# A change to a kernel

A Trainium2 kernel in raw Bass. Each change is traced through the code before it is run; then its result is given, and at the end why.

## The inputs

From the reference program:

~~~python
D_MODEL = 1024
BATCH = 1
SEQ = 512
DEPTH = 1
D_MIX = D_MODEL
HEAD_SIZE = 64
RWKV_DIM = D_MIX // 2
RWKV_HEADS = RWKV_DIM // HEAD_SIZE
POOL_DIM = D_MIX - RWKV_DIM
POOL_WINDOWS = (2, 4, 8, 16)
POOL_GROUPS = len(POOL_WINDOWS)
POOL_GROUP_DIM = POOL_DIM // POOL_GROUPS
DECAY_LORA = max(32, int(round(1.8 * D_MODEL ** 0.5 / 32)) * 32)
AAA_LORA = max(32, int(round(1.8 * D_MODEL ** 0.5 / 32)) * 32)
GATE_LORA = max(32, int(round(0.6 * D_MODEL ** 0.8 / 32)) * 32)
N_DIR = 2
RWKV_IN = 3 * RWKV_DIM + N_DIR * DECAY_LORA + N_DIR * AAA_LORA + GATE_LORA
D_IN = RWKV_IN + POOL_DIM
RWKV_SPLITS = (RWKV_DIM, 2 * RWKV_DIM, 3 * RWKV_DIM,
               3 * RWKV_DIM + N_DIR * DECAY_LORA,
               3 * RWKV_DIM + N_DIR * DECAY_LORA + N_DIR * AAA_LORA)
GN_EPS = 64e-5
RMS_EPS = 1e-5
N_KEYS = 128
N_EXPERTS = N_KEYS * N_KEYS
PEER_HEADS = 8
PEER_TOPK = 16
PEER_QDIM = 256
PEER_KHALF = PEER_QDIM // 2
PEER_BLOCK = 128
DEPTH_2 = 2
CHUNK = 64
def setup_inputs(seed=0):
    out = dict(first_inputs(seed))
    for name, value in second_inputs(seed + 1).items():
        if name != "x":
            out[name + "_2"] = value
    return out
def setup_inputs(seed=0):
    import zlib
    import numpy as np
    out = dict(_drawn_inputs(seed))
    spreads = {}
    factors = {'mem_norm_2': 8.0,
     'gla_gate_b_2': 3.506,
     'gla_out_norm_2': 13.565,
     'mem_qk_norm_2': 8.0,
     'conv_b_2': 2.848}
    for name, (base, spread) in spreads.items():
        noise = np.random.default_rng([zlib.crc32(name.encode()), seed]).standard_normal(out[name].shape)
        drawn = base * np.exp(spread * noise) if base else spread * noise
        out[name] = __import__('jax').numpy.asarray(drawn.astype(out[name].dtype))
    for name, factor in factors.items():
        out[name] = (out[name] * factor).astype(out[name].dtype)
    return out
~~~

## The kernel

This version passes the check below. Parts that the changes do not touch are left out, as marked.

~~~python
from contextlib import ExitStack
import concourse.bass as bass
from concourse import mybir
F32 = mybir.dt.float32
BF16 = mybir.dt.bfloat16
U32 = mybir.dt.uint32
I32 = mybir.dt.int32
ALU = mybir.AluOpType
ACT = mybir.ActivationFunctionType
AX = mybir.AxisListType.X
P = 128
ALIGN = 256
S = 512
ST = S // P
# ... lines 15 to 18 left out
RT = RW // P
LORA = 64
GATE = 160
POOL_WINDOWS = (2, 4, 8, 16)
# ... lines 23 to 32 left out
MEM = 256
MT = MEM // P
MEM_HEADS = 4
DH = 6
GH = 4
GK = 96
# ... lines 39 to 58 left out
class Chip:
    def __init__(self):
        self.taken, self.apart = [], []
    def semaphore(self, nc, name):
        self.taken.append(nc.alloc_semaphore(name=name))
        return self.taken[-1]
def out_ahead(nc, c, name, w, k_tiles):
    taken, c.taken = c.taken, []
    stream = out_stream(nc, c, name, w, k_tiles, 2, places(c.h, 4 * S, 2) + [None, None])
    c.apart, c.taken = c.taken, taken
    return stream
def clear_semaphores(nc, c):
    nc.clear_and_free_semaphores(c.taken)
    nc.all_engine_barrier()
    c.taken, c.apart = c.apart, []
# ... lines 74 to 112 left out
def refine_root(nc, dve, done, count, of, inv, t):
    for ins in (lambda: nc.vector.tensor_tensor(t, of, inv, ALU.mult),
                lambda: nc.vector.tensor_tensor(t, t, inv, ALU.mult),
                lambda: nc.vector.tensor_scalar(t, t, -0.5, 1.5, ALU.mult, ALU.add),
                lambda: nc.vector.tensor_tensor(inv, inv, t, ALU.mult)):
# ... lines 118 to 133 left out
class SplitWeights:
    RAW = 4
    def __init__(self, nc, c, ctx, name, w, per_piece, pieces, turn, width=P, raw=None, side=None, split=2, order=None):
# ... lines 137 to 141 left out
        self.raw = ring("raw", self.RAW) if raw is None else raw
# ... lines 143 to 178 left out
    def products(self, pe, i, b, out, x_high, x_low, rows=lambda k: P, ready=None):
        pe.wait_ge(self.low_made, i * self.turn + b + 1 + self.RAW)
        piece, s = b % self.pieces, b % self.SPLIT
        for k in range(self.per_piece):
            at = piece * self.per_piece + k
            r = slice(0, rows(at))
            if ready is not None:
# ... lines 186 to 196 left out
class LateNorm:
    def __init__(self, nc, c, name, sq, total, log, inv=None, eps=EPS, refined=False, before=None):
        ctx = self.room = ExitStack() if before is None else before.room
# ... lines 200 to 203 left out
        self.nc, self.c, self.gain, self.eps, self.refined = nc, c, name, eps, refined
        self.sq, self.total, self.log = sq, total, log
        if before is None:
# ... lines 207 to 213 left out
        self.inv = sb("inv", [P, S])[:, :] if inv is None else inv
        self.bias_set, self.high_made, self.low_made = sem("bias_set"), sem("high_made"), sem("low_made")
        self.squared, self.added, self.summed, self.rooted = sem("squared"), sem("added"), sem("summed"), sem("rooted")
# ... lines 217 to 220 left out
    def part_high(self, dve, k):
        self.nc.vector.tensor_scalar(self.high[:, k, :].bitcast(F32R), self.c.x[:, k, :], col(self.c, self.gain, k), None,
                                     ALU.mult).then_inc(self.high_made, 1)
    def part_low(self, dve, k):
        dve.wait_ge(self.high_made, k + 1)
        self.nc.vector.scalar_tensor_tensor(out=self.low[:, k, :].bitcast(F32R), in0=self.c.x[:, k, :], scalar=col(self.c, self.gain, k),
                                            in1=self.high[:, k, :], op0=ALU.mult, op1=ALU.subtract).then_inc(self.low_made, 1)
    def part_high_act(self, act, k):
        self.nc.scalar.activation(self.high[:, k, :].bitcast(F32R), self.c.x[:, k, :], ACT.Copy, scale=col(self.c, self.gain, k)).then_inc(self.high_made, 1)
    def square(self, act, k):
        if k >= 2:
            act.wait_ge(self.added, max(k - 2, 1))
        self.nc.scalar.activation(self.sq[:, k % 2, :], self.c.x[:, k, :], ACT.Square).then_inc(self.squared, 1)
    def add_square(self, dve, k):
        if k == 0:
            return
        dve.wait_ge(self.squared, k + 1)
        if k >= 2:
            dve.wait_ge(self.added, k - 1)
        before = self.total if k >= 2 else self.sq[:, 0, :]
        self.nc.vector.tensor_tensor(self.total, before, self.sq[:, k % 2, :], ALU.add).then_inc(self.added, 1)
    def sum(self, pe):
        pe.wait_ge(self.added, DT - 1)
        self.nc.tensor.matmul(self.ps[:, :], self.c.ones[:, :], self.total, start=True, stop=True).then_inc(self.summed, 1)
    def root(self, act):
        act.wait_ge(self.bias_set, 1)
        act.wait_ge(self.summed, 1)
        self.nc.scalar.activation(self.log, self.ps[:, :], ACT.Ln, scale=1.0 / D, bias=self.bias[:, 0:1]).then_inc(self.rooted, 1)
        act.wait_ge(self.rooted, 1)
        self.nc.scalar.activation(self.inv, self.log, ACT.Exp, scale=-0.5).then_inc(self.rooted, 1)
    def refine(self, dve):
        dve.wait_ge(self.rooted, 2)
        if self.refined:
            self.nc.vector.tensor_scalar(self.mean[:, :], self.ps[:, :], 1.0 / D, self.eps, ALU.mult, ALU.add).then_inc(self.refined_, 1)
            dve.wait_ge(self.refined_, 1)
            refine_root(self.nc, dve, self.refined_, 1, self.mean[:, :], self.inv, self.log)
# ... lines 257 to 305 left out
def residual_split(nc, c, name, stream, k_tiles, parts, high, low, begun=0, whole=None, rows=lambda k: P, late=None, following=None, ahead=0, store=None, shared=False):
# ... lines 307 to 310 left out
    with ExitStack() as ctx:
# ... lines 312 to 318 left out
        splits = following if following is not None and isinstance(following, SplitWeights) else None
        with nc.Block() as block:
            @block.sync
            def _(sp):
                for b in range(begun, pieces):
                    stream.load(sp, b)
                    if splits and b == pieces - 7:
                        if whole is not None:
# ... lines 327 to 334 left out
                elif following is not None:
                    for b in range(ahead):
                        following.load(sp, b)
                if store is not None:
# ... lines 339 to 350 left out
            if late or whole is not None:
                @block.scalar
                def _(act):
                    if whole is not None:
# ... lines 355 to 363 left out
            def _(dve):
                if late:
                    late.begin(dve)
                if whole is not None:
# ... lines 368 to 394 left out
            def _(pe):
# ... lines 396 to 401 left out
                for part, (k0, k1) in enumerate(spans):
                    for k in range(k0, k1):
                        if whole is not None:
# ... lines 405 to 455 left out
def feed_forward(nc, c, name, weights, down, late, conv, ff_high, ff_low, after=None, following=None, ahead=0, store=None):
# ... lines 457 to 461 left out
    with ExitStack() as ctx:
# ... lines 463 to 477 left out
        with nc.Block() as block:
            @block.sync
            def _(sp):
# ... lines 481 to 485 left out
                if following is not None:
# ... lines 487 to 490 left out
                if store is not None:
# ... lines 492 to 519 left out
            def _(act):
# ... lines 521 to 533 left out
                if after is not None:
# ... lines 535 to 539 left out
            def _(dve):
# ... lines 541 to 546 left out
                def turn_steps(i, first, last):
                    for s in range(slots):
# ... lines 549 to 554 left out
                        nc.vector.tensor_tensor(ps[s][:, :], ps[s][:, :], late.inv, ALU.mult).then_inc(scaled, 1)
# ... lines 556 to 574 left out
                if after is not None:
                    after.begin(dve)
                for j, (tile, part) in enumerate(down.order):
# ... lines 578 to 583 left out
                    if after is not None and tile < DT - 1:
# ... lines 585 to 615 left out
def mixer_in(nc, c, x_t, w, p_t, o, room, keep, pool_w, inv_count, tanh_w, ups):
# ... lines 617 to 622 left out
    with late.room, ExitStack() as ctx:
# ... lines 624 to 634 left out
        kept = c.semaphore(nc, "in_kept")
# ... lines 636 to 647 left out
        with nc.Block() as block:
            @block.sync
            def _(sp):
# ... lines 651 to 664 left out
                sp.wait_ge(late.summed, 1)
# ... lines 666 to 732 left out
            def _(dve):
# ... lines 734 to 776 left out
                for j, tile in enumerate(order):
                    i, s = j // slots, j % slots
                    weights.wait_tile(dve, i, s)
                    nc.vector.tensor_tensor(ps[s][:, :], ps[s][:, :], late.inv, ALU.mult).then_inc(scaled, 1)
# ... lines 781 to 918 left out
def mixer_gates(nc, c, p_t, tanh_w, ups, kk, lw, a, kd, gate, bonus, ahead):
    with ExitStack() as ctx:
# ... lines 921 to 925 left out
        length, inv = sb("length", [P, RT, S]), sb("inv", [P, RT, S])
        less_k_a = sb("less_k_a", [P, RT])
        sq, ksum = c.h[:, 0:RT, :], c.h[:, RT:2 * RT, :]
# ... lines 929 to 931 left out
        squared, length_summed, bounded, rooted = sem("squared"), sem("length_summed"), sem("bounded"), sem("rooted")
# ... lines 933 to 938 left out
        with nc.Block() as block:
            @block.scalar
            def _(act):
                def square(m):
                    nc.scalar.activation(sq[:, m, :], p_t[:, T_K + m, :], ACT.Square, scale=col(c, "k_k", m)).then_inc(squared, 1)
                def root(n):
                    act.wait_ge(bounded, 2 * n + 2)
                    nc.scalar.activation(half(inv, n), half(length, n), ACT.Ln).then_inc(rooted, 1)
                    act.wait_ge(rooted, 3 * n + 1)
                    nc.scalar.activation(half(inv, n), half(inv, n), ACT.Exp, scale=-0.5).then_inc(rooted, 1)
                    act.wait_ge(rooted, 3 * n + 2)
                    nc.scalar.activation(half(sq, n), half(inv, n), ACT.Square).then_inc(rooted, 1)
# ... lines 951 to 979 left out
            def _(pe):
                def length_of(m):
                    pe.wait_ge(squared, m + 1)
                    nc.tensor.matmul(pb[:, m, :], c.ones64[:, :], sq[:, m, :], start=True, stop=True).then_inc(length_summed, 1)
# ... lines 984 to 1012 left out
            def _(dve):
# ... lines 1014 to 1025 left out
                def refine(n):
                    t = half(sq, n)
                    dve.wait_ge(rooted, 3 * n + 3)
                    nc.vector.scalar_tensor_tensor(out=t, in0=half(length, n), scalar=-0.5, in1=t, op0=ALU.mult, op1=ALU.mult).then_inc(stepped, 1)
                    for m in (2 * n, 2 * n + 1):
                        nc.vector.scalar_tensor_tensor(out=kk[:, m, :], in0=p_t[:, T_K + m, :], scalar=col(c, "k_k", m), in1=inv[:, m, :],
# ... lines 1032 to 1056 left out
def norm_and_out(nc, c, name, forward, backward, gate, bonus, y_high, y_low, w_out, late, following):
# ... lines 1058 to 1062 left out
    with ExitStack() as ctx:
# ... lines 1064 to 1070 left out
        sq, log, inv, step = (sb(x, [P, 2, S]) for x in ("sq", "log", "inv", "step"))
# ... lines 1072 to 1074 left out
        eps_set, centre_made, centred, squared, spread, rooted = (
            sem(x) for x in ("eps_set", "centre_made", "centred", "squared", "spread", "rooted"))
# ... lines 1077 to 1080 left out
        with nc.Block() as block:
# ... lines 1082 to 1100 left out
            def _(pe):
# ... lines 1102 to 1106 left out
                def variance(m):
                    pe.wait_ge(squared, m + 1)
                    if m >= 2:
                        pe.wait_ge(refined, 3 * (m - 2) + 1)
                    nc.tensor.matmul(var[:, m % 2, :], c.ones64[:, :], sq[:, m % 2, :], start=True, stop=True).then_inc(spread, 1)
# ... lines 1112 to 1150 left out
            def _(act):
                def square(m):
# ... lines 1153 to 1155 left out
                    nc.scalar.activation(sq[:, m % 2, :], dev[:, m % 2, :], ACT.Square).then_inc(squared, 1)
                def root(m):
# ... lines 1158 to 1162 left out
                    nc.scalar.activation(inv[:, m % 2, :], log[:, m % 2, :], ACT.Exp, scale=-0.5).then_inc(rooted, 1)
                    act.wait_ge(rooted, 3 * m + 2)
                    nc.scalar.activation(sq[:, m % 2, :], inv[:, m % 2, :], ACT.Square).then_inc(rooted, 1)
# ... lines 1166 to 1190 left out
            def _(dve):
                def gate_dev(m):
                    dve.wait_ge(squared, m + 1)
                    nc.vector.scalar_tensor_tensor(out=gate[:, m, :], in0=dev[:, m % 2, :], scalar=col(c, "ln_w", m),
                                                   in1=gate[:, m, :], op0=ALU.mult, op1=ALU.mult).then_inc(dev_gated, 1)
                def refine(m):
                    r, t = inv[:, m % 2, :], step[:, m % 2, :]
                    dve.wait_ge(rooted, 3 * m + 3)
                    nc.vector.scalar_tensor_tensor(out=t, in0=var[:, m % 2, :], scalar=HEAD * GN_EPS, in1=sq[:, m % 2, :],
# ... lines 1200 to 1282 left out
        nothing = lambda at: None
# ... lines 1284 to 1575 left out
def peer_scores(nc, c, weights, late, keys_t, scores, topk, ahead):
# ... lines 1577 to 1579 left out
    with ExitStack() as ctx:
# ... lines 1581 to 1587 left out
        kept = c.semaphore(nc, "wq_kept")
# ... lines 1589 to 1592 left out
        with nc.Block() as block:
# ... lines 1594 to 1615 left out
            def _(dve):
# ... lines 1617 to 1624 left out
                for j in range(tiles):
# ... lines 1626 to 1630 left out
                    nc.vector.tensor_tensor(q[:, j % slots, :], ps[j % slots][:, :], late.inv, ALU.mult).then_inc(q_ready, 1)
                    k = j - first_unit
                    if 0 <= k < DT:
                        nc.vector.scalar_tensor_tensor(out=c.h[:, k, :], in0=c.x[:, k, :], scalar=col(c, "norm2", k), in1=late.inv,
# ... lines 1635 to 1763 left out
        both = best[:, :, :].rearrange("p (h a) k -> p h a k", a=2)
# ... lines 1765 to 1808 left out
def first_choice_and_memory(nc, c, a, topk, h_n, table, ahead):
    with ExitStack() as ctx:
# ... lines 1811 to 1814 left out
        sq = sb("sq", [P, DT, MEM])
        log = sb("log", [P, MEM])
        inv = sb("inv", [P, MEM])
# ... lines 1818 to 1822 left out
        key_sq, key_log, key_inv = ([sb(f"key_{x}{n}", [P, 2, MEM]) for n in range(2)] for x in ("sq", "log", "inv"))
# ... lines 1824 to 1833 left out
        squared, summed, logged, rooted = sem("squared"), sem("summed"), sem("logged"), sem("rooted")
        root_turned, root_kept = sem("root_turned"), sem("root_kept")
        key_done, key_copied, key_rooted, key_squared, key_summed, key_logged, key_raised, key_normed, key_kept = (
            sem(f"key_{x}") for x in ("done", "copied", "rooted", "squared", "summed", "logged", "raised", "normed", "kept"))
        value_done, value_kept = sem("value_done"), sem("value_kept")
        with nc.Block() as block:
# ... lines 1840 to 1856 left out
            def _(pool):
                topk.count_ranks(nc.gpsimd)
                nc.gpsimd.memset(eps[:, :], EPS).then_inc(eps_set, 1)
                for n in range(2):
                    pool.wait_ge(rooted, 1)
                    pool.wait_ge(key_copied, n + 1)
                    nc.gpsimd.tensor_tensor(c.mem_k[n][:, :, :], c.mem_k[n][:, :, :], inv[:, :].unsqueeze(1).to_broadcast([P, 2, MEM]),
# ... lines 1864 to 1878 left out
            def _(act):
# ... lines 1880 to 1882 left out
                def square_key(n):
                    act.wait_ge(key_rooted, n + 1)
                    nc.scalar.activation(key_sq[n][:, :, :], c.mem_k[n][:, :, :], ACT.Square).then_inc(key_squared, 1)
# ... lines 1886 to 1903 left out
                for n in range(4):
                    nc.scalar.activation(sq[:, 2 * n:2 * n + 2, :], ahead.homes[n][:, :, :], ACT.Square).then_inc(squared, 1)
                for k in range(DT):
                    ahead.scale(c, 1, k).then_inc(scaled_made, 1)
                act.wait_ge(summed, 1)
# ... lines 1909 to 1911 left out
                nc.scalar.activation(inv[:, :], log[:, :], ACT.Exp, scale=-0.5).then_inc(rooted, 1)
# ... lines 1913 to 1927 left out
            def _(pe):
# ... lines 1929 to 1952 left out
                pe.wait_ge(squared, 4)
                for k in range(DT):
                    mm = nc.tensor.matmul(ps_sum[:, 0:MEM], c.ones[:, :], sq[:, k, :], start=(k == 0), stop=(k == DT - 1))
                mm.then_inc(summed, 1)
                key(1)
                pe.wait_ge(rooted, 1)
                for t in range(MT):
                    mm = nc.tensor.transpose(ps_inv[:, t, :], inv[:, t * P:(t + 1) * P], c.ident[:, :])
# ... lines 1961 to 2438 left out
                with dve.Fori(0, KEYS // per - 1) as i:
                    turn(i, False)
                turn(KEYS // per - 1, True)
                dve.wait_ge(row_summed, KEYS + 4)
                nc.vector.tensor_tensor(row_sum[:, 0, :], row_sum[:, 0, :], row_sum[:, 1, :], ALU.add).then_inc(rows_added, 1)
                dve.wait_ge(used, KEYS + SLOTS)
                for k in range(DT):
                    dve.wait_ge(row_turned, k + 1)
                    nc.vector.tensor_tensor(c.x[:, k, :], acc[k][:, :], c.x[:, k, :], ALU.add).then_inc(added, 1)
            @block.tensor
            def _(pe):
                def products(i, b, start=False, stop=False):
                    pe.wait_ge(low_made, i * BODY + b + 1 + 4)
                    pe.wait_ge(w_low_made, i * BODY + b + 1 + 2)
                    s = b % SLOTS
                    for k in range(DT):
                        mm = three_passes(nc, acc[k][:, P:S], high[:, s, k, :], low[:, s, k, :], w_high[:, s, :], w_low[:, s, :], start=start, stop=stop)
                    mm.then_inc(used, 1)
                for b in range(BODY):
                    products(0, b, start=(b == 0))
                with pe.Fori(1, KEYS // BODY - 1) as i:
                    for b in range(BODY):
                        products(i, b)
                for b in range(BODY):
                    products(KEYS // BODY - 1, b, stop=(b == BODY - 1))
                pe.wait_ge(rows_added, 1)
                for k in range(DT):
                    nc.tensor.transpose(acc[k][:, 0:P], row_sum[:, 0, k * P:(k + 1) * P], c.ident[:, :]).then_inc(row_turned, 1)
def diff_attention(nc, c, qk, v, strips, lam, mem_k, mem_v, projection):
    heads = [("diff", h) for h in range(DH)] + [("mem", t) for t in range(MEM_HEADS // 2)]
    items = [(kind, h, at) for kind, h in heads for at in range(ST)]
    n_items = len(items)
    logs = 4
    with ExitStack() as ctx:
        def sb(name, shape):
            return ctx.enter_context(nc.sbuf_tensor(f"da_{name}", shape, F32))
        def sem(name):
            return c.semaphore(nc, f"da_{name}")
        logits = sb("logits", [P, logs, 2, S])
        least = sb("least", [P, 2, 2])
        sums = sb("sums", [P, 2, 2])
        per = sb("per", [P, 2, 2])
        weights_t = sb("weights_t", [P, 2, ST, P])
        out = sb("out", [P, S])
        sq = sb("sq", [P, S])
        inv = sb("inv", [P, S])
        gain = sb("gain", [P, 1])
        none = sb("none", [P, MEM])
        vz = sb("vz", [P, MT, MEM_HEADS, P])
        ps = [[ctx.enter_context(nc.psum_tensor(f"da_ps{a}{b}", [P, S], F32)) for b in range(2)] for a in range(2)]
        pt = [ctx.enter_context(nc.psum_tensor(f"da_pt{a}", [P, ST, P], F32)) for a in range(2)]
        po = [ctx.enter_context(nc.psum_tensor(f"da_po{a}", [P, S], F32)) for a in range(2)]
        made, zeroed, placed = sem("constants_made"), sem("zeroed"), sem("memory_values_placed")
        scored, biased, raised, inverted, second_made, weighed = (sem(n) for n in ("scored", "biased", "raised", "inverted", "second_made", "weighed"))
        turned, kept, summed = sem("turned"), sem("kept"), sem("summed")
        taken, squared, normed, logged, rooted, finished = (sem(n) for n in ("taken", "squared", "normed", "logged", "rooted", "finished"))
        def width(i):
            kind, _, at = items[i]
            return (at + 1) * P if kind == "diff" else MEM
        def blocks(i):
            if items[i][0] == "diff":
                return [(kt, 0, kt * P) for kt in range(items[i][2] + 1)]
            return [(2 * j + kt, j, kt * P) for j in range(2) for kt in range(MT)]
        def head_behind(s, lag):
            i = s - lag
            return i // ST if 0 <= i < n_items and i % ST == ST - 1 else None
        def diff_behind(s, lag):
            n = head_behind(s, lag)
            return n if n is not None and n < DH else None
        steps = n_items + 8
        with nc.Block() as block:
            @block.sync
            def _(sp):
                for b in range(2):
                    projection.load(sp, b)
            @block.gpsimd
            def _(pool):
                nc.gpsimd.memset(none[:, :], 0.0).then_inc(zeroed, 1)
                nc.gpsimd.memset(vz[:, :, :, :], 0.0).then_inc(zeroed, 1)
                pool.wait_ge(zeroed, 2)
# ... lines 2519 to 2524 stand in the diff
                    kind, h, at = items[i]
                    here = slice(at * P, (at + 1) * P)
                    if i >= 2:
                        pe.wait_ge(biased, 2 * (i - 1))
                    for j in range(2):
                        rows = slice(j * HEAD, (j + 1) * HEAD)
                        if kind == "diff":
                            queries, keys = qk[rows, h, here], qk[rows, DH + h, 0:width(i)]
                        else:
                            queries, keys = qk[rows, 2 * DH + h, here], mem_k[rows, h, :]
                        nc.tensor.matmul(ps[i % 2][j][:, 0:width(i)], queries, keys, start=True, stop=True).then_inc(scored, 1)
                def turn(i):
                    pe.wait_ge(weighed, i + 1)
                    if i >= 2:
                        pe.wait_ge(kept, i - 1)
                    for place, j, k in blocks(i):
                        mm = nc.tensor.transpose(pt[i % 2][:, place, :], logits[:, i % logs, j, k:k + P], c.ident[:, :])
                    mm.then_inc(turned, 1)
                def add_values(i):
                    kind, h, at = items[i]
                    pe.wait_ge(kept, i + 1)
                    if at == 0 and i // ST >= 2:
                        pe.wait_ge(logged, i // ST - 1)
                    if i == DH * ST:
                        pe.wait_ge(placed, MEM_HEADS)
                    mine = blocks(i)
                    for n, (place, j, k) in enumerate(mine):
                        values = v[:, k // P, h * P:(h + 1) * P] if kind == "diff" else vz[:, k // P, 2 * h + j, :]
                        mm = nc.tensor.matmul(po[i // ST % 2][:, at * P:(at + 1) * P], values, weights_t[:, i % 2, place, :],
                                              start=(n == 0), stop=(n == len(mine) - 1))
# ... lines 2555 to 2560 stand in the diff
                        score(s)
                    if 0 <= s - 3 < n_items:
                        turn(s - 3)
                    if 0 <= s - 4 < n_items:
                        add_values(s - 4)
                    if diff_behind(s, 6) is not None:
                        length(diff_behind(s, 6))
            @block.vector
            def _(dve):
                def bias(i, j):
                    kind, h, at = items[i]
                    n = width(i)
                    dve.wait_ge(scored, 2 * i + j + 1)
                    if i >= logs:
                        dve.wait_ge(turned, i - logs + 1)
                    by = strips[:, h, S - n:S] if kind == "diff" else none[:, :]
                    nc.vector.tensor_tensor_reduce(out=logits[:, i % logs, j, 0:n], in0=ps[i % 2][j][:, 0:n], in1=by, scale=1.0, scalar=-NEG,
                                                   op0=ALU.add, op1=ALU.min, accum_out=least[:, i % 2, j:j + 1]).then_inc(biased, 1)
                def invert(i):
                    dve.wait_ge(raised, 2 * i + 2)
                    nc.vector.reciprocal(per[:, i % 2, :], sums[:, i % 2, :]).then_inc(inverted, 1)
                def second(i):
                    dve.wait_ge(inverted, i + 1)
                    if items[i][0] == "mem":
                        return
                    mine = logits[:, i % logs, 1, 0:width(i)]
                    nc.vector.tensor_scalar(mine, mine, per[:, i % 2, 1:2], lam[:, 0:1], ALU.mult, ALU.mult).then_inc(second_made, 1)
                def weigh(i):
                    n, both = width(i), logits[:, i % logs, :, 0:width(i)]
                    if items[i][0] == "mem":
                        nc.vector.tensor_tensor(both, both, per[:, i % 2, :].unsqueeze(2).to_broadcast([P, 2, n]), ALU.mult).then_inc(weighed, 1)
                        return
                    dve.wait_ge(second_made, i + 1)
                    nc.vector.scalar_tensor_tensor(out=both[:, 0, :], in0=both[:, 0, :], scalar=per[:, i % 2, 0:1], in1=both[:, 1, :],
# ... lines 2595 to 2605 stand in the diff
                for s in range(steps):
                    if s == DH * ST:
                        dve.wait_ge(zeroed, 2)
                    if s < n_items:
                        bias(s, 0)
                    if 0 <= s - 1 < n_items:
                        invert(s - 1)
                    if s < n_items:
                        bias(s, 1)
                    if 0 <= s - 1 < n_items:
                        second(s - 1)
                    if diff_behind(s, 5) is not None:
# ... lines 2618 to 2625 stand in the diff
                    mine = logits[:, i % logs, j, 0:width(i)]
                    act.wait_ge(biased, 2 * i + j + 1)
                    nc.scalar.activation(mine, mine, ACT.Exp, scale=-1.0, bias=least[:, i % 2, j:j + 1], accum_out=sums[:, i % 2, j:j + 1]).then_inc(raised, 1)
                def keep(i):
                    act.wait_ge(turned, i + 1)
                    if i >= 2:
                        act.wait_ge(summed, i - 1)
                    n = len(blocks(i))
# ... lines 2634 to 2640 stand in the diff
                    act.wait_ge(logged, h + 1)
                    nc.scalar.activation(inv[:, :], sq[:, :], ACT.Exp, scale=-0.5).then_inc(rooted, 1)
                def take_memory(t):
                    act.wait_ge(summed, (DH + t + 1) * ST)
                    nc.scalar.activation(c.y[:, DH + t, :], po[(DH + t) % 2][:, :], ACT.Copy).then_inc(taken, 1)
                nc.scalar.preload_act_table_set("natural_log_exp_and_others")
                act.wait_ge(made, 2)
                for s in range(steps):
                    if s < n_items:
                        raise_(s, 0)
                        raise_(s, 1)
                    if 0 <= s - 3 < n_items:
                        keep(s - 3)
                    h = head_behind(s, 5)
                    if h is not None:
                        square(h) if h < DH else take_memory(h - DH)
                    if diff_behind(s, 6) is not None:
                        root(diff_behind(s, 6))
def memory_attention(nc, c, name, q, k, v, tile_at, r, projection):
    with ExitStack() as ctx:
        def sb(name_, shape):
            return ctx.enter_context(nc.sbuf_tensor(f"{name}_{name_}", shape, F32))
        def sem(name_):
            return c.semaphore(nc, f"{name}_{name_}")
        vz = sb("vz", [P, MT, MEM_HEADS, P])
        w = sb("w", [P, 2, 2, MEM])
        low = sb("low", [P, 2, 2])
        sums = sb("sums", [P, 2, 2])
        w_t = sb("w_t", [P, 2, 4, P])
        ps = [ctx.enter_context(nc.psum_tensor(f"{name}_ps{a}", [P, 2, S], F32)) for a in range(2)]
        pt = [ctx.enter_context(nc.psum_tensor(f"{name}_pt{a}", [P, 4, P], F32)) for a in range(2)]
        po = [ctx.enter_context(nc.psum_tensor(f"{name}_po{a}", [P, S], F32)) for a in range(2)]
        spread = sem("v_spread")
        placed = sem("v_placed")
        scored = sem("scored")
        maxed = sem("maxed")
        raised = sem("raised")
        inverted = sem("inverted")
        weighed = sem("weighed")
        turned = sem("turned")
        kept = sem("kept")
        summed = sem("summed")
        steps = [(t, s) for t in range(2) for s in range(ST)]
        n_steps = len(steps)
        with nc.Block() as block:
            @block.sync
            def _(sp):
                for b in range(2):
                    projection.load(sp, b)
            @block.gpsimd
            def _(pool):
                nc.gpsimd.memset(vz[:, :, :, :], 0.0).then_inc(spread, 1)
                pool.wait_ge(spread, 1)
                for h in range(MEM_HEADS):
                    at = h % 2 * HEAD
                    nc.gpsimd.tensor_copy(vz[:, :, h, at:at + HEAD], v[:, :, h * HEAD:(h + 1) * HEAD]).then_inc(placed, 1)
                for n in range(2 * GH):
                    nc.gpsimd.tensor_tensor(c.y[0:GK, n, :], c.y[0:GK, n, :], r[0:GK, n, :], ALU.mult)
            @block.tensor
            def _(pe):
                for i in range(n_steps + 2):
                    if i < n_steps:
                        t, s = steps[i]
                        if i >= 2:
                            pe.wait_ge(raised, 2 * (i - 1))
                        for h in range(2):
                            rows = slice(h * HEAD, (h + 1) * HEAD)
                            mm = nc.tensor.matmul(ps[i % 2][:, h, 0:MEM], q[rows, t, s * P:(s + 1) * P], k[rows, t, :], start=True, stop=True)
                        mm.then_inc(scored, 1)
                    if i >= 2:
                        j = i - 2
                        t, s = steps[j]
                        pe.wait_ge(kept, j + 1)
                        pe.wait_ge(placed, MEM_HEADS)
                        for n in range(4):
                            h, kt = n // 2, n % 2
                            mm = nc.tensor.matmul(po[t][:, s * P:(s + 1) * P], vz[:, kt, 2 * t + h, :], w_t[:, j % 2, n, :],
                                                  start=(n == 0), stop=(n == 3))
                        mm.then_inc(summed, 1)
                    if 1 <= i <= n_steps:
# ... lines 2721 to 2743 left out
            def _(act):
                nc.scalar.preload_act_table_set("natural_log_exp_and_others")
                for i in range(n_steps + 1):
# ... lines 2747 to 2753 left out
                    if i:
                        j = i - 1
                        act.wait_ge(turned, j + 1)
                        if j >= 2:
                            act.wait_ge(summed, j - 1)
                        nc.scalar.activation(w_t[:, j % 2, :, :], pt[j % 2][:, :, :], ACT.Copy).then_inc(kept, 1)
                for t in range(2):
                    act.wait_ge(summed, (t + 1) * ST)
                    nc.scalar.activation(c.y[:, tile_at + t, :], po[t][:, :], ACT.Copy)
# ... lines 2763 to 2771 left out
def project_diff(nc, c, a, stream, begun, qk, v, strips, lam):
# ... lines 2773 to 2776 left out
    with ExitStack() as ctx:
# ... lines 2778 to 2783 left out
        turned = sb("bias_turned", [P, DH, S])
        head_inv = sb("head_inv", [P, 2, S])
        hot = sb("bias_hot", [BUCKETS, far])
        line = sb("bias_line", [DH, far])
        flip = sb("bias_flip", [P, P])
        tab = sb("bias_table", [BUCKETS, DH])
        small = sb("small", [P, 32])
        gain, head_gain, pair = small[:, 0:DT], small[:, 8:11], small[:, 11:13]
# ... lines 2792 to 2795 left out
        scratch = nc.dram_tensor("bias_scratch", [DH, far], F32).ap()
# ... lines 2797 to 2801 left out
        squared, summed, totalled, rooted, stepped, root_made = (sem(n) for n in ("squared", "summed", "totalled", "rooted", "stepped", "root_made"))
# ... lines 2803 to 2810 left out
        with nc.Block() as block:
            @block.sync
            def _(sp):
# ... lines 2814 to 2821 left out
                source = bass.AP(tensor=scratch.tensor, offset=0, ap=[[1, P], [far, DH], [1, S]])
# ... lines 2823 to 2836 left out
            def _(act):
# ... lines 2838 to 2853 left out
                for k in range(DT):
                    nc.scalar.activation(high[:, k, :].bitcast(F32R), c.x[:, k, :], ACT.Copy, scale=gain[:, k:k + 1]).then_inc(x_high, 1)
                for k in range(DT):
                    if k >= 2:
                        act.wait_ge(summed, 2 * max(k - 2, 1))
                    nc.scalar.activation(sq_x[:, k % 2, :], c.x[:, k, :], ACT.Square).then_inc(squared, 1)
                    nc.scalar.activation(sq_w[:, k % 2, :], c.x[:, k, :], ACT.Square, scale=col(c, "norm_f", k)).then_inc(squared, 1)
# ... lines 2861 to 2872 left out
                for j in range(tiles):
# ... lines 2874 to 2876 left out
                    nc.scalar.activation(head_sq[:, j % 2, :], qk[:, j, :], ACT.Square).then_inc(head_squared, 1)
# ... lines 2878 to 2883 left out
            def _(dve):
                def x_part(k):
                    dve.wait_ge(x_high, k + 1)
                    nc.vector.scalar_tensor_tensor(out=low[:, k, :].bitcast(F32R), in0=c.x[:, k, :], scalar=gain[:, k:k + 1], in1=high[:, k, :],
                                                   op0=ALU.mult, op1=ALU.subtract).then_inc(x_low, 1)
                def add_squares(k):
                    dve.wait_ge(squared, 2 * k + 2)
                    if k >= 2:
                        dve.wait_ge(summed, 2 * (k - 1))
                    for sq, total in ((sq_x, sum_x), (sq_w, sum_w)):
                        nc.vector.tensor_tensor(total, total if k >= 2 else sq[:, 0, :], sq[:, k % 2, :], ALU.add).then_inc(summed, 1)
# ... lines 2895 to 2897 left out
                def head_scale(j):
                    dve.wait_ge(head_rooted, j + 1)
                    g = head_gain[:, 0:1] if j < DH else head_gain[:, 1:2] if j < 2 * DH else head_gain[:, 2:3]
# ... lines 2901 to 2906 left out
                nc.vector.tensor_tensor(gain, col(c, "norm_f", 0, DT), col(c, "attn0", 0, DT), ALU.mult).then_inc(constant, 1)
# ... lines 2908 to 2921 left out
                for k in range(1, DT):
# ... lines 2923 to 2926 left out
                    if k in (5, 6):
                        dve.wait_ge(looked_up, k - 4)
                        if k == 5:
                            nc.vector.tensor_copy(line[:, 0:S], lengths[0][0:DH, :]).then_inc(line_made, 1)
                        else:
                            nc.vector.tensor_copy(line[:, S:far], lengths[1][0:DH, 0:P]).then_inc(line_made, 1)
# ... lines 2933 to 2941 left out
                for u in range(units):
                    if first_flip < u <= first_flip + DH:
# ... lines 2944 to 2960 left out
                dve.wait_ge(strip_kept, DH)
# ... lines 2962 to 2964 left out
            def _(pe):
# ... lines 2966 to 3011 left out
                nc.tensor.matmul(lengths[0][0:DH, :], tab[:, :], hot[:, 0:S], start=True, stop=True).then_inc(looked_up, 1)
                nc.tensor.matmul(lengths[1][0:DH, 0:P], tab[:, :], hot[:, S:far], start=True, stop=True).then_inc(looked_up, 1)
                for u in range(2, units):
                    tile(u) if u < tiles else values(u - tiles)
                    if u == 3:
                        pe.wait_ge(line_made, 2)
                        pe.wait_ge(summed, 2 * (DT - 1))
# ... lines 3019 to 3030 left out
                    if first_flip <= u < first_flip + DH:
# ... lines 3032 to 3039 left out
def gla_attention(nc, c, qk, v, r, log_a, output_gates, late):
    chunks = S // GC
    steps = chunks - 1
    with ExitStack() as ctx:
# ... lines 3044 to 3062 left out
        sq = sb("sq", [GK, 2, S])
        inv = sb("inv", [GK, S])
# ... lines 3065 to 3067 left out
        po = [ctx.enter_context(nc.psum_tensor(f"gla_po{n}", [P, S], F32)) for n in range(2)]
# ... lines 3069 to 3074 left out
        gate_bank = po + [spare] * (2 * GH - 2)
        out_bank = lambda h, a: po[a] if h + 1 < GH else (spare, po[0])[a]
# ... lines 3077 to 3082 left out
        summed, gaps = sem("decays_summed"), sem("decays_left")
# ... lines 3084 to 3088 left out
        squared, normed, logged, rooted = sem("squared"), sem("normed"), sem("logged"), sem("rooted")
        y_made = sem("y_made")
        pool_met, dve_met = sem("pool_wait_met"), sem("vector_wait_met")
        with nc.Block() as block:
# ... lines 3093 to 3113 left out
            def _(dve):
# ... lines 3115 to 3121 left out
                def decays(h):
                    if h:
                        dve.wait_ge(decay_made, h)
                    nc.vector.tensor_tensor_scan(g[:, :], restart[:, :], log_a[0:GK, h, :], 0.0, ALU.mult, ALU.add).then_inc(summed, 1)
                    dve.wait_ge(summed, h + 1)
# ... lines 3127 to 3167 left out
                def finish(h):
                    dve.wait_ge(rooted, h + 1)
                    for a in range(2):
                        nc.vector.scalar_tensor_tensor(out=c.y[0:GK, h * 2 + a, :], in0=out_bank(h, a)[0:GK, :], scalar=col(c, "gla_out", a, parts=GK),
                                                       in1=inv[:, :], op0=ALU.mult, op1=ALU.mult).then_inc(y_made, 1)
                def keep_gates(n):
                    dve.wait_ge(output_gates.used, n + 1)
                    nc.vector.tensor_tensor(r[0:GK, n, :], gate_bank[n][0:GK, :], late.inv[0:GK, :], ALU.mult).then_inc(gates_kept, 1)
# ... lines 3176 to 3192 left out
                for s in range(GH + 1):
# ... lines 3194 to 3211 left out
                    if s:
                        finish(s - 1)
            @block.scalar
            def _(act):
                def raise_(h):
                    act.wait_ge(summed, h + 1)
# ... lines 3218 to 3230 left out
                def root(h):
                    for a in range(2):
# ... lines 3233 to 3235 left out
                        nc.scalar.activation(sq[:, a, :], out_bank(h, a)[0:GK, :], ACT.Square).then_inc(squared, 1)
# ... lines 3237 to 3241 left out
                    nc.scalar.activation(inv[:, :], pn, ACT.Ln, scale=1.0 / GV, bias=c.eps[0:GK, 0:1]).then_inc(logged, 1)
                    act.wait_ge(logged, h + 1)
                    nc.scalar.activation(inv[:, :], inv[:, :], ACT.Exp, scale=-0.5).then_inc(rooted, 1)
# ... lines 3245 to 3264 left out
            def _(pe):
# ... lines 3266 to 3318 left out
                def lengths(h):
                    pe.wait_ge(squared, 2 * h + 2)
# ... lines 3321 to 3324 left out
                    for a in range(2):
                        mm = nc.tensor.matmul(pn, c.ones[0:GK, 0:GK], sq[:, a, :], start=(a == 0), stop=(a == 1))
# ... lines 3327 to 3477 left out
def project_gla(nc, c, a, stream, begun, late, output_gates, qk, v, r, mem_q, log_a):
# ... lines 3479 to 3490 left out
    with ExitStack() as ctx:
# ... lines 3492 to 3512 left out
        with nc.Block() as block:
# ... lines 3514 to 3527 left out
            def _(act):
# ... lines 3529 to 3554 left out
                for j in range(2):
                    act.wait_ge(kept, first_mq + j + 1)
                    nc.scalar.activation(head_sq[:, j, :], mem_q[:, j, :], ACT.Square).then_inc(head_squared, 1)
# ... lines 3558 to 3565 left out
            def _(dve):
                def keep(u):
# ... lines 3568 to 3570 left out
                    bank, inv = ps[u % ring][0:m, :], late.inv[0:m, :]
                    if kind == "gq":
                        nc.vector.scalar_tensor_tensor(out=qk[0:m, n, :], in0=bank, scalar=float(GK) ** -0.5, in1=inv, op0=ALU.mult, op1=ALU.mult).then_inc(kept, 1)
                    else:
                        out = {"gl": low_rank[:, :], "mq": mem_q[:, n % 2, :], "gk": qk[0:m, GH + n % GH, :]}[kind]
                        nc.vector.tensor_tensor(out, bank, inv, ALU.mult).then_inc(kept, 1)
# ... lines 3577 to 3607 left out
            def _(pe):
# ... lines 3609 to 3638 left out
                for u in range(units):
# ... lines 3640 to 3642 left out
                    if u == 2:
                        pe.wait_ge(late.rooted, 2)
                        for t in range(ST):
                            mm = nc.tensor.transpose(late.ps[:, t * P:(t + 1) * P], late.inv[:, t * P:(t + 1) * P], c.ident[:, :])
# ... lines 3647 to 3660 left out
def attention_layer(nc, c, a, layer, stream, late=None):
    with ExitStack() as ctx:
# ... lines 3663 to 3665 left out
        if layer == 0:
            qk = sb("qk", [P, 14, S])
            strips = sb("strips", [P, DH, S])
# ... lines 3669 to 3761 left out
def shape_constants(np):
    t = np.arange(S)
    inv = [1.0 / (np.clip(t + w // 2, 0, S) - np.clip(t - w // 2, 0, S)) for w in POOL_WINDOWS]
# ... lines 3765 to 3770 left out
    return {"inv_count": np.stack(inv).astype(np.float32),
# ... lines 3772 to 3784 left out
~~~

## The check

Each version is built for the chip and then run in the instruction-level simulator with its race detector on. The run must end, and the outputs must be finite and agree with the reference within bounds. A version can fail by a data race, a semaphore race, a deadlock, NaN or inf, wrong values, a read of memory that it has not written, or a refusal by the build. The simulator fills memory that was never written with NaN and refuses most reads of bytes that still belong to an earlier tile.

## Change 1, to the kernel above

~~~diff
--- before.py
+++ after.py
@@ -2519,6 +2519,9 @@
                 for h in range(MEM_HEADS):
                     at = h % 2 * HEAD
                     nc.gpsimd.tensor_copy(vz[:, :, h, at:at + HEAD], mem_v[:, :, h * HEAD:(h + 1) * HEAD]).then_inc(placed, 1)
+                for h in range(DH):
+                    pool.wait_ge(rooted, h + 1)
+                    nc.gpsimd.tensor_tensor(c.y[:, h, :], out[:, :], inv[:, :], ALU.mult).then_inc(finished, 1)
             @block.tensor
             def _(pe):
                 def score(i):
@@ -2555,6 +2558,7 @@
                     mm.then_inc(summed, 1)
                 def length(h):
                     pe.wait_ge(squared, h + 1)
+                    pe.wait_ge(taken, h + 1)
                     nc.tensor.matmul(po[h % 2][:, :], c.ones[:, :], sq[:, :], start=True, stop=True).then_inc(normed, 1)
                 for s in range(steps):
                     if s < n_items:
@@ -2595,11 +2599,9 @@
                                                    op0=ALU.mult, op1=ALU.add).then_inc(weighed, 1)
                 def take_out(h):
                     dve.wait_ge(summed, (h + 1) * ST)
-                    nc.vector.tensor_copy(out[:, :], po[h % 2][:, :]).then_inc(taken, 1)
-                def finish(h):
-                    dve.wait_ge(rooted, h + 1)
-                    nc.vector.scalar_tensor_tensor(out=c.y[:, h, :], in0=out[:, :], scalar=gain[:, 0:1], in1=inv[:, :],
-                                                   op0=ALU.mult, op1=ALU.mult).then_inc(finished, 1)
+                    if h:
+                        dve.wait_ge(finished, h)
+                    nc.vector.tensor_scalar(out[:, :], po[h % 2][:, :], gain[:, 0:1], None, ALU.mult).then_inc(taken, 1)
                 nc.vector.memset(c.eps[:, 0:1], EPS).then_inc(made, 1)
                 nc.vector.tensor_scalar(gain[:, :], col(c, "diff_out"), 1.0 - LAM_INIT, None, ALU.mult).then_inc(made, 1)
                 dve.wait_ge(made, 2)
@@ -2618,8 +2620,6 @@
                         take_out(diff_behind(s, 5))
                     if 0 <= s - 1 < n_items:
                         weigh(s - 1)
-                    if diff_behind(s, 7) is not None:
-                        finish(diff_behind(s, 7))
             @block.scalar
             def _(act):
                 def raise_(i, j):
@@ -2634,7 +2634,7 @@
                     nc.scalar.activation(weights_t[:, i % 2, 0:n, :], pt[i % 2][:, 0:n, :], ACT.Copy).then_inc(kept, 1)
                 def square(h):
                     act.wait_ge(taken, h + 1)
-                    nc.scalar.activation(sq[:, :], out[:, :], ACT.Square).then_inc(squared, 1)
+                    nc.scalar.activation(sq[:, :], po[h % 2][:, :], ACT.Square).then_inc(squared, 1)
                 def root(h):
                     act.wait_ge(normed, h + 1)
                     nc.scalar.activation(sq[:, :], po[h % 2][:, :], ACT.Ln, scale=1.0 / P, bias=c.eps[:, 0:1]).then_inc(logged, 1)
~~~

### Trace

1. The diff, hunk by hunk.
 - Pool: after the `vz` copies, six trips wait on `rooted` and multiply `out` by `inv` into `c.y[:, h, :]`, incrementing `finished`.
 - PE `length`: adds a wait `taken >= h + 1` before it overwrites `po[h % 2]`.
 - DVE `take_out`: waits `finished >= h` for nonzero h, then writes `out = po[h % 2] * gain`. `finish` is deleted.
 - DVE loop: the call of `finish` at lag 7 is deleted.
 - ACT `square`: its input changes from `out` to `po[h % 2]`. Its wait on `taken` stays.

2. Arithmetic. Before, `out` held po, and the result was `(out * gain) * inv`. Now `out` holds po times gain, and Pool computes `out * inv`, the same product in the same order. Would the normalisation now include the gain? `square` reads `po[h % 2][:, :]`, which is unscaled, so `sq` holds the same squares, and Ln still receives the mean square of po. The gain enters once. Values are unchanged.

3. Operand legality. Pool reads `out` and `inv` and writes `c.y`. The first two come from `nc.sbuf_tensor`. `c.y` serves as a Pool destination in `memory_attention` too, and the new access `c.y[:, h, :]` is a plain [128, 512] slice. The Trainium skill's PSUM page bars GpSimd from PSUM, and the PSUM reads stay on DVE and ACT. `take_out` has one tensor input from PSUM and a [P,1] SBUF scalar, and `None` with one op is the form `part_high` uses. The scalar `gain` is written by the second increment of `made`, and `dve.wait_ge(made, 2)` stands before the DVE loop. The PSUM read by ACT is a legal fp32 read of a bank.

4. Schedule by hand. `n_items` = (6 + 2) * 4 = 32 and `steps` = 40. Head h ends with item 4h + 3. So `take_out(h)` and `square(h)` fall at s = 4h + 8, and `length(h)` and `root(h)` at 4h + 9. For h = 0 these are 8 and 9; for h = 2, 16 and 17; for h = 5, 28 and 29. All lie below 40, so each of the six heads is visited once. Pool expects `rooted` 1 to 6, and `root` increments it six times.

5. Does the PSUM bank of head h meet two engines at once? `take_out(h)` waits `summed >= (h + 1) * ST`: 4 for h = 0, 12 for h = 2, 24 for h = 5. DVE's read completes and raises `taken`. ACT starts its read only after `act.wait_ge(taken, h + 1)`, so the two readers are serial. PE's length matmul waits `squared >= h + 1` and also `taken >= h + 1`, so it writes after both reads. ACT's Ln waits `normed`. Head h + 2 reuses the bank: its first `add_values` waits `logged >= i // ST - 1`. For head 2 that is 1, for head 7 it is 6. `logged` h + 1 follows the Ln and, in front of it, the square, through `normed` and `squared`. Meanwhile PE adds head h + 1 into the other `po` tensor, each [128, 512] fp32 and 2 KiB, one whole bank. No collision remains.

6. Can Pool read `out` before DVE has written it, or DVE overwrite it early? Pool trip h waits `rooted >= h + 1`. That increment follows `logged`, `normed`, `squared` and `taken` of the same head, so `out` of head h is complete. DVE's next write, `take_out(h + 1)`, waits `finished >= h + 1`, raised by Pool's trip h at its completion. At h = 0 nothing has read `out`, and no wait is needed. At head 5 the wait is `finished >= 5`, Pool's trip for head 4. Both directions close.

7. `inv` lost its DVE reader and gained a Pool reader. Would `root(h)` overwrite it while Pool still reads head h - 1? The Exp of head h follows `normed` h + 1, then `squared` h + 1, then `taken` h + 1, and that `take_out` waited `finished >= h`. Pool's trip h - 1 is therefore complete. For head 3: `finished` 3, `taken` 4, `squared` 4, `normed` 4, then the Exp. It is ordered.

8. `sq` also needs a look, since ACT no longer waits on anything DVE's `finish` did. `square(h)` overwrites `sq`, which the previous Exp read and the previous length matmul read. The Exp's completion raised `rooted` to h, Pool waited for it, `finished` h followed, and `take_out(h)` raised `taken` h + 1, on which `square(h)` waits. The matmul is covered by `normed` h, which `root(h - 1)` waited for. Inside `root`, Ln writes `sq` after `normed`, and Exp waits `logged`. The old chain through DVE is replaced by an equal one through Pool.

9. Semaphores. `taken` has two incrementing engines: DVE six times, then ACT in `take_memory` for counts 7 and 8. Could ACT's increment satisfy PE's new wait for 6? `take_memory(0)` waits `summed >= 28`, and PE supplies 28 in `add_values(27)` at s = 31, after `length(5)` at s = 29 on the same queue. DVE's later counts are held likewise: `take_out(h + 1)` needs `finished` h + 1, hence `rooted` h + 1, hence `length(h)`. So no increment overtakes a wait. `finished` is raised by Pool alone, and `rooted` by ACT alone. Pool's wait for `rooted` h + 1 is passed before head h + 1 can be rooted, since that needs `finished` h + 1.

10. Deadlock. `take_out(h)` at s = 4h + 8 can block DVE until Pool's trip h - 1. That trip needs `root(h - 1)` at s = 4h + 5 on ACT and `length(h - 1)` at s = 4h + 5 on PE. For h = 1, DVE at s = 12 waits for PE and ACT work of s = 9. PE up to s = 9 needs `biased`, `weighed`, `kept`, `squared` and `taken` counts. The latest from DVE is `taken` 1 for `length(0)`, raised by `take_out(0)`, which DVE issues at s = 8. ACT up to s = 9 needs `biased` to 20, given by DVE in `bias(9, 1)` at s = 9, before s = 12. No cycle. For h = 5 the same offsets hold, 28 against 25. On Pool, the `placed` increments that `add_values(24)` needs stand before the new loop, so blocking on `rooted` cannot starve them.

11. Is Pool's in-order pair behaviour a risk? The Trainium skill's GPSIMD page warns that a core may read stale bytes another core wrote in the previous Pool instruction. Each trip reads only what DVE and ACT wrote, on the same partitions it writes, and successive trips write distinct `c.y` tiles. No Pool result is read by Pool there.

12. Ends and other writers of `c.y`. `take_memory` writes tiles 6 and 7, and Pool writes 0 to 5, disjoint. The last trip is not waited on inside the function, just as the removed `finish` was not. It sits in the same `nc.Block`. `memory_attention` also ends its Pool stream with `c.y` writes that carry no increment, so block ends do serve as the boundary for Pool writes. No new tensor is allocated.

13. Weighing. No fault was found. The riskiest new access is Pool's read of `out` and `inv` against their next overwrites, closed by `dve.wait_ge(finished, h)` in `take_out` and the chain from it through `taken`, `squared` and `normed`. The forecast is that the version meets the check with unchanged values, leaving a small doubt for the block boundary.

Verdict before the run: it passes the check (chance of passing: 94 in 100).

### Result

The version passed the check.

## Why change 1 passed

A near version failed with a data race:

~~~text
PsumBankConflict: PSUM bank conflict (core 0): Activation READ(da_po0) and the earlier DVE READ(da_po0) both use PSUM bank 6, partitions 0-31, and nothing orders them: the earlier instruction is DVE instruction #2769 and engine Activation is only synchronized with DVE instructions through #2767.
[cut]
~~~

From that version to this one:

~~~diff
--- before.py
+++ after.py
@@ -2634,5 +2634,5 @@
                     nc.scalar.activation(weights_t[:, i % 2, 0:n, :], pt[i % 2][:, 0:n, :], ACT.Copy).then_inc(kept, 1)
                 def square(h):
-                    act.wait_ge(summed, (h + 1) * ST)
+                    act.wait_ge(taken, h + 1)
                     nc.scalar.activation(sq[:, :], po[h % 2][:, :], ACT.Square).then_inc(squared, 1)
                 def root(h):
~~~

The easiest place to break is the new read in `square`: `sq[:, :], po[h % 2][:, :], ACT.Square`. It takes its input from the same PSUM tensor that `take_out` reads on DVE with `nc.vector.tensor_scalar(out[:, :], po[h % 2][:, :], gain[:, 0:1], None, ALU.mult)`. Before the change, ACT read the SBUF copy `out`, so `act.wait_ge(taken, h + 1)` was the data wait for `out` and, through `squared`, held the length matmul behind DVE's read of the bank. It now also keeps two PSUM readers apart, because `taken` is raised when the DVE read completes.

The near version replaced it with `act.wait_ge(summed, (h + 1) * ST)`. `take_out` waits on the same count (and, for nonzero h, on `finished`), so nothing ordered the two reads against each other. The message names an Activation read and a DVE read of `da_po0` in bank 6, with ACT synchronized only through #2767 while the DVE read is #2769. The likely pair is `square` and `take_out` of an even head. The rule is in the message and on the skill's PSUM page: two engines on one bank and quadrant conflict even when both only read.

The length matmul is held behind both reads by `pe.wait_ge(squared, h + 1)`, since `square` waited for `taken`, and `out` and `inv` are guarded by `pool.wait_ge(rooted, h + 1)` before Pool's reads and by `dve.wait_ge(finished, h)`. The latter keeps `out` until Pool has used it and, by way of `taken`, `squared` and `normed`, keeps `inv` until then too.

On a chip. No chip run of this version is shown, and a pass in the simulator leaves that open.

The trace in hindsight. The forecast was right. Step 5 decided it: the DVE read raises `taken`, ACT waits for it, and the matmul follows both reads. Steps 6 and 7 close the reuse of `out` and `inv`. Recounted: `take_out` falls at s = 4h + 8 and `root` at 4h + 9; `take_memory(0)` waits for 28. Step 12 rests on an inference from `memory_attention`, that the block end covers Pool writes without a later wait; the pass settles that doubt for the simulator only.

To carry over. When an engine's input moves from an SBUF copy to the PSUM bank that another engine copies from, check that it waits for that copy's completion, or the copy for its read, and that the two do not merely both wait for the matmul, since two unordered reads of one bank and quadrant also conflict.
